# A change to a kernel

A Trainium2 kernel in Tile. Each change is traced through the code before it is run; then its result is given, and at the end why.

## The inputs

From the reference program:

~~~python
D_MODEL = 1024
BATCH = 1
SEQ = 256
DEPTH = 2
GRID_W = 64
CTX_LEN = 256
N_MOD = 9
RMS_EPS = 1e-6
GN_EPS = 1e-6
D_FF = 2816
NA_HEADS = 8
NA_HEAD_DIM = 64
NA_WIDTH = NA_HEADS * NA_HEAD_DIM
WIN_R = 8
WIN_C = 16
HY_WIDTH = D_MODEL - NA_WIDTH
HY_BANDS = 8
HY_EMB = 1 + 2 * HY_BANDS
HY_ORDER = 64
HY_TARGET = 1e-2
HY_FAST_PCT = 0.3
HY_SLOW_PCT = 1.5
EVEN_IN = 3 * NA_WIDTH + 3 * HY_WIDTH
EVEN_CAT = NA_WIDTH + HY_WIDTH
RET_HEADS = 4
RET_KEY_DIM = D_MODEL // RET_HEADS
RET_VAL_DIM = 2 * RET_KEY_DIM
RET_QK = RET_HEADS * RET_KEY_DIM
RET_V = RET_HEADS * RET_VAL_DIM
RET_IN = 2 * RET_QK + 2 * RET_V
RET_CHUNK = 128
ROPE_BASE = 10000.0
DEPTH_2 = 1
HEAD_DIM = 64
MIX_WIDTH = D_MODEL
N_HEADS = MIX_WIDTH // HEAD_DIM
N_HEADS_B = N_HEADS // 4
N_HEADS_A = N_HEADS - N_HEADS_B
WIDTH_A = N_HEADS_A * HEAD_DIM
WIDTH_B = N_HEADS_B * HEAD_DIM
DILATED_PATTERNS = ((128, 1), (512, 4), (2048, 16))
DIL_BLOCK = 128
MOBA_BLOCK = 256
MOBA_TOPK = 3
MOBA_QCHUNK = 64
def setup_inputs(seed=0):
    out = dict(first_inputs(seed))
    for name, value in second_inputs(seed + 1).items():
        if name != "x":
            out[name + "_2"] = value
    return out
def setup_inputs(seed=0):
    import zlib
    import numpy as np
    out = dict(_drawn_inputs(seed))
    spreads = {}
    factors = {'na_q_gain': 8.0,
     'na_k_gain': 8.0,
     'na_rpb': 8.0,
     'hy_conv_b': 8.0,
     'hy_fb1': 6.974,
     'hy_fb2': 6.078,
     'hy_fb3': 5.008,
     'hy_freq': 8.0,
     'g_out_b_2': 3.424,
     'g_cross_2': 8.0,
     'g_mem_2': 8.0,
     'g_ffn2_2': 3.884}
    for name, (base, spread) in spreads.items():
        noise = np.random.default_rng([zlib.crc32(name.encode()), seed]).standard_normal(out[name].shape)
        drawn = base * np.exp(spread * noise) if base else spread * noise
        out[name] = jnp.asarray(drawn.astype(out[name].dtype))
    for name, factor in factors.items():
        out[name] = (out[name] * factor).astype(out[name].dtype)
    return out
~~~

## The kernel

This version passes the check below. Parts that the changes do not touch are left out, as marked.

~~~python
from contextlib import ExitStack, nullcontext
from functools import partial
import numpy as np
import concourse.bass as bass
import concourse.tile as tile
from concourse import bacc as _bacc
from concourse import mybir
from concourse._compat import with_exitstack
FT = mybir.dt.float32
FR = mybir.dt.float32r
AF = mybir.ActivationFunctionType
OP = mybir.AluOpType
AX = mybir.AxisListType.X
S = 256
D = 1024
KT = 8
FF = 2816
NFF = 22
EPS = 1e-6
NEG = -1e30
GROUPS = ((0, 8), (8, 16), (16, 22))
def tables():
# ... lines 23 to 45 left out
    t["t_const"] = np.concatenate([
        np.eye(128),
        np.full((128, 1), 1 / 1024), np.full((128, 1), 1 / 768), np.full((128, 1), 1 / 256),
        np.tile(np.eye(32, 2), (4, 1))], 1)
    return {k: np.ascontiguousarray(v, dtype=np.float32) for k, v in t.items()}
def by_rows(a):
    return np.concatenate([a[..., :128, :128], a[..., 128:, :]], -1)
# ... lines 53 to 67 left out
def weights(a):
    def cut(w, n):
        k, m = w.shape
        return w.reshape(k // 128, 128, m // n, n).transpose(2, 1, 0, 3).reshape(m // n, 128, k // 128 * n)
    def cols(w, *spans):
        return np.concatenate([w[:, i:j] for i, j in spans], 1)
    out = {}
# ... lines 75 to 91 left out
WEIGHTS = ("ffn_a_in", "ffn_a_out", "ffn_b_in", "ffn_b_out", "even_in", "even_out", "ret_in", "ret_out", "w_ffn1_gu_2",
           "w_ffn1_down_2", "w_in_2", "w_out_2", "w_cq_2", "w_ckv_2", "w_co_2", "w_ffn2_gu_2", "w_ffn2_down_2")
LOW = -100
T5 = 8
VEC = (("c", 16), ("bmod0", 72), ("bmod1", 72), ("norm", 48), ("ffn1", 8), ("mix", 8), ("out_a", 6), ("out_b", 2),
       ("cross", 8), ("mem", 8), ("ffn2", 8), ("final", 8), ("convw", 36), ("convb", 12), ("hyd", 4), ("qk", 2),
       ("hyb", 4))
VECS = sum(n for _, n in VEC)
def layouts(a):
    cols = lambda *ks: np.concatenate([a[k].reshape(-1, 128).T for k in ks], 1)
# ... lines 102 to 107 left out
    v["qk"] = np.tile(np.concatenate([a["na_q_gain"], a["na_k_gain"]]).T, (2, 1))
# ... lines 109 to 115 left out
class Kernel:
    def __init__(self, ctx, tc, d):
        self.tc, self.nc, self.d = tc, tc.nc, d
        nc = self.nc
        self.cp = ctx.enter_context(tc.tile_pool(name="cp", bufs=1))
        self.stp = ctx.enter_context(tc.tile_pool(name="stp", bufs=6))
        self.wp = ctx.enter_context(tc.tile_pool(name="wp", bufs=11))
        self.hp = ctx.enter_context(tc.tile_pool(name="hp", bufs=16))
        self.gp = ctx.enter_context(tc.tile_pool(name="gp", bufs=20))
        self.fp = ctx.enter_context(tc.tile_pool(name="fp", bufs=8))
        self.tp = ctx.enter_context(tc.tile_pool(name="tp", bufs=2))
        self.mp = ctx.enter_context(tc.tile_pool(name="mp", bufs=1))
        self.ap = ctx.enter_context(tc.tile_pool(name="accp", bufs=2))
        self.sp = ctx.enter_context(tc.tile_pool(name="sp", bufs=4))
        self.pp = ctx.enter_context(tc.tile_pool(name="pp", bufs=2, space=bass.MemoryType.PSUM))
        self.dp = ctx.enter_context(tc.tile_pool(name="dp", bufs=1, space=bass.MemoryType.DRAM))
        cst = self.cp.tile([128, 133], FT, name="cst")
        nc.sync.dma_start(cst, d["t_const"])
        vec = self.cp.tile([128, VECS], FT, name="vec")
# ... lines 135 to 143 left out
        self.mhalf = self.cp.tile([128, 16], FT, name="mhalf")
        nc.gpsimd.memset(self.mhalf, -0.5)
        self.x = [self.cp.tile([128, 512], FT, name=f"x{k}") for k in range(KT)]
# ... lines 147 to 151 left out
        self.rate = 0
    def settle(self):
        if self.later:
            self.later.pop(0)()
    def fill(self, n=1):
        for _ in range(min(n, len(self.queue))):
            self.queue.pop(0)()
    def ps(self, tag):
        return self.pp.tile([128, 512], FT, name="p" + tag, tag="p" + tag)
    def t(self, tag, dt=FT, bufs=2):
        return self.tp.tile([128, 512], dt, name="t" + tag, tag="t" + tag, bufs=bufs)
    def g(self, dt=FT):
        return self.gp.tile([128, 512], dt, name="g", tag="g")
    def f(self, dt=FT):
        return self.fp.tile([128, 512], dt, name="f", tag="f")
    def h(self, dt=FT):
        return self.hp.tile([128, 512], dt, name="h", tag="h")
    def small(self, n, tag="n"):
        bufs = 6 if tag == "l" else 4
        return self.sp.tile([128, 16], FT, name="s" + tag, tag="s" + tag, bufs=bufs)[:, :n]
    def split(self, src, hi, lo):
        self.nc.scalar.activation(hi, src, AF.Copy)
        self.nc.vector.tensor_sub(lo, src, hi.bitcast(FT))
    def pair(self, alloc, n):
        if n == 512:
            return alloc(FR), alloc(FR)
        a = alloc(FR)
        return a[:, :256], a[:, 256:]
    def stage(self):
        return self.stp.tile([128, 1024], FT, name="st", tag="st")
    def w(self, dt=FR):
        return self.wp.tile([128, 1024], dt, name="w", tag="w")
    def wide(self, *srcs):
        n = sum(src.shape[-1] for src in srcs)
        st, o = self.stage()[:, :n], 0
        for src in srcs:
            self.nc.sync.dma_start(st[:, o:o + src.shape[-1]], src)
            o += src.shape[-1]
        pair = self.w()[:, :n], self.w()[:, :n]
        self.split(st, *pair)
        return pair
    def wblock(self, src, n=128):
        return [t.rearrange("p (k n) -> p k n", n=n) for t in self.wide(src)]
    def wblocks(self, w, b0):
        return [self.wblock(w[b]) for b in (b0, b0 + 1)]
    def wblocks_at(self, w, cg):
        return self.wblocks(w, 2 * cg)
    def mm3(self, out, lh, ll, rh, rl, start, stop):
        mm = self.nc.tensor.matmul
        mm(out, ll, rh, start=start, stop=False, skip_group_check=True)
        mm(out, lh, rl, start=False, stop=False, skip_group_check=True)
        return mm(out, lh, rh, start=False, stop=stop, skip_group_check=True)
    def mm4(self, out, lhsT, rhs, start=True, stop=True):
        return self.nc.tensor.matmul(out, lhsT, rhs, start=start, stop=stop, skip_group_check=True)
    def vectors(self):
# ... lines 207 to 209 left out
        self.gain = {k: v[k] for k in ("ffn1", "mix", "out_a", "out_b", "cross", "mem", "ffn2", "final")}
        self.convw = v["convw"].rearrange("p (a n) -> p a n", a=3)
        self.convb, self.hyd, self.hyb = v["convb"], v["hyd"], v["hyb"]
        self.cs = self.cp.tile([128, 8, 32], FT, name="cs")
        nc.gpsimd.memset(self.cs, 0.0)
        nc.scalar.activation(self.cs[:, :, 0:2], v["c"].rearrange("p (s k) -> p k s", s=2), AF.Silu)
        self.modv = [self.cp.tile([128, 72, 2], FT, name=f"modv{l}") for l in range(2)]
        self.modA = [self.cp.tile([128, 3, 8, 2], FT, name=f"modA{l}") for l in range(2)]
        self.gate = [self.cp.tile([128, 3, 8, 2], FT, name=f"gate{l}") for l in range(2)]
        self.half = self.cp.tile([128, 1], FT, name="half")
        nc.gpsimd.memset(self.half, 0.5)
        self.one = self.cp.tile([128, 1], FT, name="one")
        nc.gpsimd.memset(self.one, 1.0)
        self.qkg = self.cp.tile([128, 2], FT, name="qkg")
        nc.vector.tensor_scalar(self.qkg[:, 0:1], v["qk"][:, 0:1], 0.125, None, op0=OP.mult)
        nc.vector.tensor_scalar(self.qkg[:, 1:2], v["qk"][:, 1:2], 1.0, None, op0=OP.mult)
    def spread_c(self):
        nc = self.nc
        self.cb = [self.cp.tile([128, 1024], FT, name=f"cb{s}") for s in range(2)]
        for t, k in zip(self.cb, ("c", "c_ctx")):
            src = self.d[k]
            nc.sync.dma_start(t, bass.AP(tensor=src.tensor, offset=src.offset, ap=[[0, 128], [1, 1024]]))
            nc.scalar.activation(t, t, AF.Silu)
    def mod_steps(self, l, chs):
        return [partial(self.mod_part, l, ch, b) for ch in chs for b in range(8)]
    def mod_part(self, l, ch, b):
        nc = self.nc
        S = 1 if l == 1 and ch >= 5 else 2
        v = self.modv[l][:, 8 * ch:8 * ch + 8, :S]
        n = 8 * ch + b
        st = self.stage()
        nc.sync.dma_start(st, self.d["l_mod"][72 * l + n - 16])
        with self.tc.high_priority(LOW):
            for s in range(S):
                nc.vector.tensor_tensor_reduce(
                    out=self.mp.tile([128, 1024], mybir.dt.bfloat16, name="junk", tag="junk"), in0=st, in1=self.cb[s], scale=1.0,
# ... lines 246 to 255 left out
    def sq_add(self, key, src, first):
        nc = self.nc
        n = src.shape[-1]
        if first:
            self.acc[key] = self.ap.tile([128, 256], FT, name="acc", tag="acc")
            nc.scalar.activation(self.acc[key][:, :n], src, AF.Square)
        else:
            q = self.t("3")[:, :n]
            nc.scalar.activation(q, src, AF.Square)
            nc.vector.tensor_add(self.acc[key][:, :n], self.acc[key][:, :n], q)
    def rstd_sums(self, key, width):
        nc = self.nc
        acc = self.acc.pop(key)
        pb = self.ps("d")
        for u in range(2):
            self.mm4(pb[:, 256 + u:257 + u], acc[:, 128 * u:128 * u + 128], self.inv[width])
        ms = self.small(2)
        nc.vector.tensor_scalar(ms, pb[:, 256:258], EPS, None, op0=OP.add)
        rs = self.small(2)
        nc.gpsimd.tensor_tensor(rs, ms, self.mhalf[:, :2], op=OP.pow)
        return rs, pb
    def rstd_spread(self, rs, pb):
        for u in range(2):
            self.nc.tensor.transpose(pb[:, 128 * u:128 * u + 128], rs[:, u:u + 1].to_broadcast([128, 128]), self.ident)
        return pb[:, :256]
    def rstd_rows(self, key, width):
        rs, pb = self.rstd_sums(key, width)
        return rs, self.rstd_spread(rs, pb)
    def load_rows(self, key, src):
        nc = self.nc
        st = [self.stage() for _ in range(2)]
# ... lines 287 to 297 left out
        return st
    def norm_apply(self, src, A, B, pb, hi, lo):
        nc = self.nc
        t = self.t("4")[:, :256]
        nc.vector.scalar_tensor_tensor(t, src, A, pb, op0=OP.mult, op1=OP.mult)
        if B is None:
            self.split(t, hi, lo)
        else:
            nc.scalar.activation(hi, t, AF.Identity, bias=B)
            nc.vector.scalar_tensor_tensor(lo, t, B, hi.bitcast(FT), op0=OP.add, op1=OP.subtract)
    def alloc_h(self, n):
        return [self.pair(self.h, n) for _ in range(KT)]
    def first_norm(self, wi):
        nc = self.nc
        w = self.d["l_mod0"]
        hs = self.alloc_h(512)
        ws = []
        def load(q):
            sv = []
            for k in range(KT):
                v = self.f() if q == 2 else self.g()
                nc.sync.dma_start(v, w[q, :, k])
                sv.append(v)
            return sv
        def product(q):
            pm[q] = self.ps("c")
            for k in range(KT):
                g = 32 * (k % 4)
                last = self.mm4(pm[q][g:g + 32, :], self.cs[:, k, :], svs[q][k], k < 4, k >= 4)
            return last
# ... lines 328 to 347 left out
        def part(k):
            for j in range(2):
                for p, i in zip(pss[j], range(2)):
                    wh, wl = ws[2 * (k // 4) + i]
                    o = 512 * j + 128 * (k % 4)
                    last = self.mm3(p, wh[:, o:o + 128], wl[:, o:o + 128], hs[k][0], hs[k][1], k == 0, k == KT - 1)
            return last
        def weights(k0):
            ks = slice(128 * k0, 128 * k0 + 512)
            ws.extend(self.wide(wi[b][:, ks], wi[b + 1][:, ks]) for b in (0, NFF))
# ... lines 358 to 362 left out
        pss = [(self.ps("a"), self.ps("b")) for _ in range(2)]
        pbs = [self.rstd_spread(self.rs.pop(("x", s)), self.ps("d")) for s in range(2)]
        pm = {}
        last = None
        def do(f, *a):
            nonlocal last
            with self.tc.issue_after(last.ins) if last else nullcontext():
                last = f(*a)
        for q in range(4):
# ... lines 372 to 380 left out
    def norm_mod(self, l, j, ns, alloc=None):
        hs = []
        alloc = alloc or (lambda: self.alloc_h(256 * ns))
        def part(s):
            if s >= ns:
                return []
            if not hs:
                hs.extend(alloc())
            sl = slice(256 * s, 256 * s + 256)
            hold = []
            def sums():
                hold.extend(self.rstd_sums(("x", s), 1024))
            def apply():
                pb = self.rstd_spread(*hold)
                for k in range(KT):
                    self.norm_apply(self.x[k][:, sl], self.modA[l][:, j, k, s:s + 1],
                                    self.modv[l][:, 24 * j + k, s:s + 1], pb, hs[k][0][:, sl], hs[k][1][:, sl])
            return [sums, apply]
        return hs, part
    def scaled(self, src, gain, hi, lo):
        nc = self.nc
        nc.scalar.activation(hi, src, AF.Copy, scale=gain)
        nc.vector.scalar_tensor_tensor(lo, src, gain, hi.bitcast(FT), op0=OP.mult, op1=OP.subtract)
    def late_rstd(self, key, width):
        rs, pb = self.rstd_rows(key, width)
        rb = self.g()[:, :256]
        self.nc.vector.tensor_copy(rb, pb)
        return rs, rb
    def norm_late(self, gain):
        hs = self.alloc_h(256)
        for k in range(KT):
            self.scaled(self.x[k][:, :256], gain[:, k:k + 1], *hs[k])
        out = []
        def sums():
            out.extend(self.rstd_sums(("x", 0), 1024))
        def spread():
            rb = self.g()[:, :256]
            self.nc.vector.tensor_copy(rb, self.rstd_spread(*out))
            out[1] = rb
        self.later = [sums, spread]
        return hs, out
    def load_x(self, s):
        nc = self.nc
        src = self.d["x"][0] if s == 0 else self.d["ctx"][0]
        st = self.load_rows(("x", s), src)
        sl = slice(256 * s, 256 * s + 256)
        for k in range(KT):
            pt = self.ps("ab"[k % 2])
            for u in range(2):
                nc.tensor.transpose(pt[:, 128 * u:128 * u + 128], st[u][:, 128 * k:128 * k + 128], self.ident)
            if k % 2:
                nc.scalar.activation(self.x[k][:, sl], pt[:, :256], AF.Copy)
            else:
                nc.vector.tensor_copy(self.x[k][:, sl], pt[:, :256])
    def residual(self, cg, s, pss, gate, final):
        nc = self.nc
        for i, p in enumerate(pss):
            c = 2 * cg + i
            xs = self.x[c][:, 256 * s:256 * s + 256]
            nc.vector.scalar_tensor_tensor(xs, p, gate(c, s), xs, op0=OP.mult, op1=OP.add)
            if final:
                self.sq_add(("x", s), xs, c == 0)
    def project_out(self, load, kts, rhs, ns, gate, final=True, after=None, tag="c"):
        def product(ws, cg, s0, n, pss, between=None):
            for c, (wh, wl) in enumerate(ws):
                for k in range(kts):
                    rh, rl = rhs(k)
                    self.mm3(pss[c][:, :n], wh[:, k, :], wl[:, k, :], rh[:, s0:s0 + n], rl[:, s0:s0 + n],
                             k == 0, k == kts - 1)
                if c == 0 and between:
                    between()
        split = ns == 2 and final
        for cg in range(1 if split else 4):
            ws = load(cg)
            self.fill(self.rate)
            pss = [self.ps(tag) for _ in range(2)]
            product(ws, cg, 0, 256 * ns, pss)
            for s in range(ns):
                self.residual(cg, s, [p[:, 256 * s:256 * s + 256] for p in pss], gate, final)
        if split:
            wss = []
            for cg in (1, 2, 3):
                wss.append(load(cg))
                if cg < 3:
                    self.fill(self.rate)
# ... lines 466 to 474 left out
        elif final and after:
            for f in after(0):
                f()
    def ffn(self, hs, wi, wo, ns, gate, rb=None, after=None, first=None):
        nc = self.nc
        n = 256 * ns
        down = None
        for gi, (f0, f1) in enumerate(GROUPS):
            crate = self.rates[gi][0] if self.rates else 0
            prod = []
            for c in range(f0, f1, 2):
                done = first if c == 0 else None
                if not done:
                    ws = [[self.wblock(wi[b + j]) for b in (c, NFF + c)] for j in range(2)]
                self.fill(crate)
                pss = done or [(self.ps("a"), self.ps("b")) for _ in range(2)]
                groups = [[0], [1]] if (ns == 2 and c == 0 and not done) else [list(range(ns))]
                prods = [self.pair(self.g, n) for _ in range(2)]
                if ns == 1 and c == 0:
                    for ks in (range(6), range(6, KT)):
                        for j in range(2):
                            for p, (wh, wl) in zip(pss[j], ws[j]):
                                for k in ks:
                                    self.mm3(p[:, :256], wh[:, k, :], wl[:, k, :], hs[k][0], hs[k][1],
                                             k == 0, k == KT - 1)
                                if (j, p is pss[j][0]) in ((0, False), (1, True)):
                                    self.settle()
                for segs in groups:
                    sl = slice(256 * segs[0], 256 * segs[-1] + 256)
                    for j in range(2):
                        for p, (wh, wl) in zip(pss[j], ws[j]) if not done and (ns == 2 or c) else ():
                            for k in range(KT):
                                self.mm3(p[:, sl], wh[:, k, :], wl[:, k, :], hs[k][0][:, sl], hs[k][1][:, sl],
                                         k == 0, k == KT - 1)
                            if j == 0 and segs == [0] and ns == 2:
                                self.settle()
                        s = self.t("1")
                        m = self.t("2")
                        if rb is None:
                            nc.scalar.activation(s[:, sl], pss[j][0][:, sl], AF.Silu)
                            nc.vector.tensor_mul(m[:, sl], s[:, sl], pss[j][1][:, sl])
                        else:
                            nc.vector.tensor_mul(s[:, sl], pss[j][0][:, sl], rb[1])
                            nc.scalar.activation(s[:, sl], s[:, sl], AF.Silu)
                            nc.vector.tensor_mul(m[:, sl], pss[j][1][:, sl], rb[1])
                            nc.vector.tensor_mul(m[:, sl], m[:, sl], s[:, sl])
                        self.split(m[:, sl], prods[j][0][:, sl], prods[j][1][:, sl])
                prod += prods
                if down:
                    self.rate = down[0]
                    down[1]()
                    down = None
            down = self.rates[gi][1] if self.rates else 0, partial(
                self.project_out, lambda cg, f0=f0, f1=f1: [self.wblock(wo[2 * cg + c][:, 128 * f0:128 * f1])
                                                            for c in range(2)],
                f1 - f0, lambda k, prod=prod: prod[k], ns, gate, final=f1 == NFF, after=after)
        self.rate = down[0]
        down[1]()
    def mod_gate(self, l, j):
        return lambda c, s: self.gate[l][:, j, c, s:s + 1]
    def hyena_filter(self):
# ... lines 536 to 561 left out
        add, sub = [], []
# ... lines 563 to 579 left out
        self.spec = self.dp.tile([4, 128, 512], FT, name="spec")
# ... lines 581 to 588 left out
    def spectrum(self, p, cs, r, src, even):
        for i in range(2):
            o = 256 * r + 128 * i
            self.mm4(p, cs[:, o:o + 128], src[i], i == 0, i == 1)
            if i == 0:
                self.nc.scalar.activation(even, p, AF.Copy)
    def upper(self, r, even, p):
        if r == 0:
            self.nc.vector.scalar_tensor_tensor(even, even, 2.0, p, op0=OP.mult, op1=OP.subtract)
        else:
            self.nc.vector.scalar_tensor_tensor(even, even, -2.0, p, op0=OP.mult, op1=OP.add)
    def proj_tok(self, hs, w, units, evac, tags="a"):
        ws = [self.wblock(w[:, 1024 * i:1024 * i + 1024], 512) for i in range(4)]
        for u in units:
            p = self.ps(tags[u % len(tags)])
            us = slice(128 * u, 128 * u + 128)
            if u == 1:
                self.settle()
            for k in range(KT):
                if u == 0 and k == 4:
                    self.settle()
                wh, wl = ws[k // 2]
                self.mm3(p, hs[k][0][:, us], hs[k][1][:, us], wh[:, k % 2], wl[:, k % 2], k == 0, k == KT - 1)
            evac(u, p)
    def proj_feat(self, hs, w, b0, sl, evac):
        for j, (wh, wl) in enumerate(self.wblocks(w, b0)):
            p = self.ps("a")
            for k in range(KT):
                self.mm3(p[:, sl], wh[:, k, :], wl[:, k, :], hs[k][0][:, sl], hs[k][1][:, sl], k == 0, k == KT - 1)
            evac(j, p[:, sl])
    def proj_pair(self, hs, w, items):
        ws = [self.wblocks(w, b0) for b0, _ in items]
        ps = [[self.ps(t)[:, :256] for _ in range(2)] for t in "ab"]
        for ks in (range(6), range(6, KT)):
            for i in range(2):
                for j, (wh, wl) in enumerate(ws[i]):
                    for k in ks:
                        self.mm3(ps[i][j], wh[:, k, :], wl[:, k, :], *hs[k], k == 0, k == KT - 1)
                    if k < 6 and i + j == 1:
                        self.settle()
        for i, (_, evac) in enumerate(items):
            for j in range(2):
                evac(j, ps[i][j])
    def even_mixer(self, hs):
        nc, d = self.nc, self.d
        w, wt = d["wf_even_in"], d["wt_even_in"]
        qT = [self.g() for _ in range(4)]
        kT = [self.g() for _ in range(4)]
        vt = [self.g() for _ in range(4)]
        pend = []
        def qk_evac(dst, gi):
            def f(u, p):
                if len(pend) == 3:
                    pend.pop(0)()
                q = self.t("1")
                nc.scalar.activation(q, p, AF.Square)
                ss = self.small(8, "q")
                nc.vector.tensor_reduce(ss, q.rearrange("p (h e) -> p h e", h=8), axis=AX, op=OP.add)
                nc.vector.tensor_scalar(ss, ss, 1.0 / 64, EPS, op0=OP.mult, op1=OP.add)
                rs = self.small(8, "q")
                nc.gpsimd.tensor_tensor(rs, ss, self.mhalf[:, :8], op=OP.pow)
                n = self.t("5", bufs=T5)
                nc.vector.tensor_tensor(n.rearrange("p (h e) -> p h e", h=8), p.rearrange("p (h e) -> p h e", h=8),
                                        rs[:, :, None].to_broadcast([128, 8, 64]), op=OP.mult)
                pend.append(lambda: turn(dst, gi, u, n))
            return f
        def turn(dst, gi, u, n):
            pt = self.ps("d")
            for j in range(4):
                nc.tensor.transpose(pt[:, 128 * j:128 * j + 128], n[:, 128 * j:128 * j + 128], self.ident)
            for j in range(4):
                nc.vector.tensor_scalar(dst[j][:, 128 * u:128 * u + 128], pt[:, 128 * j:128 * j + 128],
                                        self.qkg[:, gi:gi + 1], None, op0=OP.mult)
        def v_evac(u, p):
            nc.scalar.activation(vt[u], p, AF.Copy)
        self.proj_tok(hs, wt[2], range(4), v_evac)
        self.proj_tok(hs, wt[0], range(4), qk_evac(qT, 0), tags="ab")
        self.proj_tok(hs, wt[1], range(4), qk_evac(kT, 1), tags="ab")
        x0, z = {}, {}
        def conv(ch, p):
            i, j = divmod(ch, 4)
            c = self.t("2") if i == 2 else self.f()
            nc.scalar.activation(c, p, AF.Identity, scale=self.convw[:, 1, ch:ch + 1], bias=self.convb[:, ch:ch + 1])
            for s in range(2):
                a = 256 * s
                nc.vector.scalar_tensor_tensor(c[:, a + 1:a + 256], p[:, a:a + 255], self.convw[:, 0, ch:ch + 1],
                                               c[:, a + 1:a + 256], op0=OP.mult, op1=OP.add)
                nc.vector.scalar_tensor_tensor(c[:, a:a + 255], p[:, a + 1:a + 256], self.convw[:, 2, ch:ch + 1],
                                               c[:, a:a + 255], op0=OP.mult, op1=OP.add)
            return c
        full = slice(0, 512)
        keep = {}
        def x1_evac(j, p):
            keep[j] = conv(4 + j, p)
        def v2_evac(j, p):
            v = conv(8 + j, p)
            z[j] = keep[j]
            nc.vector.tensor_mul(z[j], v, z[j])
        def x0_evac(j, p):
            x0[j] = conv(j, p)
        def project(b0, evac, jp):
            self.proj_feat(hs, w, b0 + 2 * jp, full, lambda j, p: evac(2 * jp + j, p))
        project(4, x1_evac, 0)
        while pend:
            pend.pop(0)()
        cat = {}
        heads = [(hh, slice(64 * hh, 64 * hh + 64)) for hh in range(2)]
        def lat_pair(j):
# ... lines 697 to 731 left out
            return po
        def ctx_pair(j, po):
            PTs = []
            ps = [self.ps("b").rearrange("p (a n) -> p a n", a=2) for _ in range(2)]
# ... lines 736 to 776 left out
        def forward(s):
# ... lines 778 to 789 left out
            Y = []
# ... lines 791 to 829 left out
    def decay_consts(self):
# ... lines 831 to 837 left out
        ab = self.small(8, "l")
        nc.vector.tensor_tensor(ab, lg, neg, op=OP.min)
# ... lines 840 to 842 left out
        nc.gpsimd.tensor_tensor(e, base, ab, op=OP.pow)
# ... lines 844 to 857 left out
        mn = self.small(8, "l")
        nc.vector.tensor_scalar(mn, lg, 0.0, None, op0=OP.min)
        self.lg = self.cp.tile([128, 24], FT, name="lg")
# ... lines 861 to 863 left out
    def retention(self, hs, after):
        nc, d = self.nc, self.d
        w, wt, wo = d["wf_ret_in"], d["wt_ret_in"], d["wf_ret_out"]
        both, lat = slice(0, 512), slice(0, 256)
# ... lines 868 to 873 left out
        nc.sync.dma_start(ij, d["t_ij"].rearrange("(a p) n -> p a n", p=128))
        def rotate(dst, p, j, scale):
            sw = self.t("1")[:, :256]
            nc.scalar.activation(sw[0:64], p[64:128], AF.Copy)
            nc.scalar.activation(sw[64:128], p[0:64], AF.Copy)
            nc.vector.scalar_tensor_tensor(dst, p, scale, rope[0][:, j, :], op0=OP.mult, op1=OP.mult)
            nc.vector.scalar_tensor_tensor(sw, sw, scale, rope[1][:, j, :], op0=OP.mult, op1=OP.mult)
            nc.vector.tensor_add(dst, dst, sw)
        def project_q(h):
            q = self.f().rearrange("p (a n) -> p a n", a=2)
            def q_evac(j, p):
                rotate(q[:, j, :], p, j, 1.0)
            self.proj_feat(hs, w, 2 * h, lat, q_evac)
            return q
        def project_k(h):
            k = [self.f() for _ in range(2)]
            def k_evac(j, p):
                rotate(k[j][:, :256], p[:, :256], j, 0.0625)
                nc.scalar.activation(k[j][:, 256:], p[:, 256:], AF.Copy, scale=0.0625)
            self.proj_feat(hs, w, 8 + 2 * h, both, k_evac)
            return k
        def project_v(h):
            v = [(self.g(FR), self.g(FR)) for _ in range(4)]
            def v_evac(u, p):
                self.split(p, *v[u])
            self.proj_tok(hs, wt[h], range(4), v_evac)
            return v
        def project_g(h):
            gs = [self.f() for _ in range(2)]
            def g_evac(u, p):
                nc.scalar.activation(gs[u], p, AF.Silu)
            self.proj_tok(hs, wt[4 + h], range(2), g_evac)
            return gs
# ... lines 907 to 937 left out
        def values(sd, v, gs):
            ys = []
            for qt in range(2):
# ... lines 941 to 949 left out
                ve = self.small(1, "q")
                nc.vector.tensor_scalar(ve, mv[:, 1:2], EPS, None, op0=OP.add)
                rs = self.small(1, "q")
                nc.gpsimd.tensor_tensor(rs, ve, self.mhalf[:, :1], op=OP.pow)
                y = self.t("5", bufs=T5)
                nc.vector.tensor_scalar(y, po, mv[:, 0:1], rs, op0=OP.subtract, op1=OP.mult)
                nc.vector.tensor_mul(y, y, gs[qt])
                ys.append(y)
            return ys
        def turn(ys):
            ch = [self.g(FR).rearrange("p (a n) -> p a n", a=2) for _ in range(2)]
            cl = [self.g(FR).rearrange("p (a n) -> p a n", a=2) for _ in range(2)]
            for qt in range(2):
                qs = slice(128 * qt, 128 * qt + 128)
                pt = self.ps("d").rearrange("p (b n) -> p b n", b=4)
                for b in range(4):
                    nc.tensor.transpose(pt[:, b, :], ys[qt][:, 128 * b:128 * b + 128], self.ident)
                for b in range(2):
                    self.split(pt[:, 2 * b:2 * b + 2, :], ch[b][:, :, qs], cl[b][:, :, qs])
            return ch, cl
        def out(h, ys):
            ch, cl = turn(ys)
            def load(cg):
                pair = [t.rearrange("p (c k n) -> p c k n", c=2, k=4) for t in self.wide(wo[h, cg])]
                return [[t[:, c] for t in pair] for c in range(2)]
            self.project_out(load, 4, lambda k: (ch[k // 2][:, k % 2, :], cl[k // 2][:, k % 2, :]),
                             1, self.mod_gate(1, 1), final=h == 3, after=after)
        q, gs = project_q(0), project_g(0)
        k, v = project_k(0), project_v(0)
        for h in range(4):
# ... lines 980 to 986 left out
                v, gs = project_v(h + 1), project_g(h + 1)
            if h == 2:
                late = ys
                continue
            if h == 3:
                out(2, late)
                self.norm_mem()
                self.mem_piece(0)
            out(h, ys)
    def mix(self, hs, norm):
        nc, d = self.nc, self.d
        w, wt = d["wf_w_in_2"], d["wt_w_in_2"]
        lat = slice(0, 256)
        qT = [self.g().rearrange("p (a n) -> p a n", a=2) for _ in range(4)]
        kT = [self.g().rearrange("p (a n) -> p a n", a=2) for _ in range(4)]
        vt = [[self.g() for _ in range(2)] for _ in range(2)]
        for i in range(4):
            def q_evac(j, p):
                nc.vector.scalar_tensor_tensor(qT[i][:, j, :], p, 0.125, norm[1], op0=OP.mult, op1=OP.mult)
            def k_evac(j, p):
                nc.vector.tensor_mul(kT[i][:, j, :], p, norm[1])
            items = (2 * i, q_evac), (8 + 2 * i, k_evac)
            if i == 0:
                self.proj_pair(hs, w, items)
            else:
                for b0, f in items:
                    self.proj_feat(hs, w, b0, lat, f)
        def v_evac(b):
            def f(u, p):
                nc.scalar.activation(vt[u][b], p, AF.Copy, scale=norm[0][:, u:u + 1])
            return f
        for b in range(2):
            self.proj_tok(hs, wt[b], range(2), v_evac(b))
        lca = self.g()
        nc.sync.dma_start(lca[:, :384], d["t_lca"])
        cat = []
        for i in range(8):
            po = self.ps("c")[:, :256]
            PTs = []
            bts, ps = [], [self.ps("b") for _ in range(2)]
            for hh in range(2):
                h = 2 * i + hh
                bt = self.h()
                nc.sync.dma_start(bt[:, :384], d["l_rel"][h])
                if h < 12:
                    nc.gpsimd.tensor_tensor(bt[:, :384], bt[:, :384], lca[:, :384], op=OP.add)
                bts.append(bt)
            for qs, ks, o in ((slice(0, 128), slice(0, 128), slice(0, 128)),
                              (slice(128, 256), slice(0, 256), slice(128, 384))):
                for hh in range(2):
                    hp = slice(64 * hh, 64 * hh + 64)
                    self.mm4(ps[hh][:, o], qT[i // 2][hp, i % 2, qs], kT[i // 2][hp, i % 2, ks])
            for p, bt in zip(ps, bts):
                s = self.t("4")
                mx = self.small(4, "a")
                sm = self.small(4, "a")
                for qt, (a, b) in enumerate(((0, 128), (128, 384))):
                    nc.vector.tensor_tensor_reduce(out=s[:, a:b], in0=p[:, a:b], in1=bt[:, a:b], scale=1.0,
                                                   scalar=-3e38, op0=OP.add, op1=OP.max, accum_out=mx[:, qt:qt + 1])
                nc.vector.tensor_scalar(mx[:, 2:4], mx[:, 0:2], -1.0, None, op0=OP.mult)
                for qt, (a, b) in enumerate(((0, 128), (128, 384))):
                    nc.scalar.activation(s[:, a:b], s[:, a:b], AF.Exp, bias=mx[:, 2 + qt:3 + qt],
                                         accum_out=sm[:, qt:qt + 1])
                nc.vector.reciprocal(sm[:, 2:4], sm[:, 0:2])
                for qt, (a, b) in enumerate(((0, 128), (128, 384))):
                    nc.vector.tensor_scalar(s[:, a:b], s[:, a:b], sm[:, 2 + qt:3 + qt], None, op0=OP.mult)
                pt = self.ps("d")
                for j in range(3):
                    nc.tensor.transpose(pt[:, 128 * j:128 * j + 128], s[:, 128 * j:128 * j + 128], self.ident)
                PT = self.t("5", bufs=T5)
                nc.scalar.activation(PT[:, :384], pt[:, :384], AF.Copy)
                PTs.append(PT)
            for u, o in ((0, 0), (1, 128)):
                for hh in range(2):
                    h = 2 * i + hh
                    self.mm4(po[64 * hh:64 * hh + 64, o:256], vt[u][h // 8][:, 64 * (h % 8):64 * (h % 8) + 64],
                             PTs[hh][:, 256 * u:256 + 128 * u], u == 0, u == 1)
            if i % 2 == 0:
                og = self.g()
            o = og[:, 256 * (i % 2):256 * (i % 2) + 256]
            nc.scalar.activation(o, po, AF.Copy)
            self.sq_add("oa" if i < 6 else "ob", o, i in (0, 6))
            cat.append(o)
        for i in self.pieces[:]:
            self.mem_piece(i)
        out, rbs = [], []
        for i in range(8):
            out.append(self.pair(self.h, 256))
            g0, n = ("out_a", i) if i < 6 else ("out_b", i - 6)
            self.scaled(cat[i], self.gain[g0][:, n:n + 1], *out[i])
        for key, width in (("oa", 768), ("ob", 256)):
            rbs.append(self.late_rstd(key, width)[1])
        w = d["wf_w_out_2"]
        for cg in range(4):
            for c, (wh, wl) in enumerate(self.wblocks(w, 2 * cg)):
                p = self.ps("c")
                for r0, r1, o in ((0, 6, 0), (6, 8, 256)):
                    for k in range(r0, r1):
                        self.mm3(p[:, o:o + 256], wh[:, k, :], wl[:, k, :], *out[k], k == r0, k == r1 - 1)
                xs = self.x[2 * cg + c][:, 0:256]
                for b in range(2):
# ... lines 1088 to 1091 left out
    def load_mem(self):
        nc, d = self.nc, self.d
        st = self.load_rows("mem", d["mem_2"][0])
        xm = [self.g().rearrange("p (a n) -> p a n", a=2) for _ in range(4)]
        for k in range(KT):
            pt = self.ps("d")
            for u in range(2):
                nc.tensor.transpose(pt[:, 128 * u:128 * u + 128], st[u][:, 128 * k:128 * k + 128], self.ident)
            nc.vector.tensor_copy(xm[k // 2][:, k % 2, :], pt[:, :256])
        self.xm = xm
    def norm_mem(self):
        xm = self.xm
        hs = self.alloc_h(256)
        pb = self.rstd_spread(self.rs.pop("mem"), self.ps("d"))
        for k in range(KT):
            self.norm_apply(xm[k // 2][:, k % 2, :], self.gain["mem"][:, k:k + 1], None, pb, *hs[k])
        self.mem = hs
        self.mk, self.mv, self.pieces = {}, {}, list(range(6))
    def mem_piece(self, i):
        nc = self.nc
        self.pieces.remove(i)
        if i < 4:
            self.mk[i] = self.f().rearrange("p (a n) -> p a n", a=2)
            def evac(j, p):
                nc.scalar.activation(self.mk[i][:, j, :], p, AF.Copy)
            self.proj_feat(self.mem, self.d["wf_w_ckv_2"], 2 * i, slice(0, 256), evac)
        else:
            for u in range(2):
                self.mv[u, i - 4] = self.f()
            def evac(u, p):
                nc.scalar.activation(self.mv[u, i - 4], p, AF.Copy)
            self.proj_tok(self.mem, self.d["wt_w_ckv_2"][i - 4], range(2), evac)
    def cross(self, hs, norm):
        nc, d = self.nc, self.d
        lat = slice(0, 256)
        cat = []
        qs = [self.g().rearrange("p (a n) -> p a n", a=2) for _ in range(4)]
        def q_evac(h):
            def f(j, p):
                nc.vector.scalar_tensor_tensor(qs[h][:, j, :], p, 0.0625, norm[1], op0=OP.mult, op1=OP.mult)
            return f
        def probs(h):
            q = qs[h]
            p = self.ps("b").rearrange("p (a n) -> p a n", a=2)
            for qt in range(2):
                for j in range(2):
                    self.mm4(p[:, qt, :], q[:, j, 128 * qt:128 * qt + 128], self.mk[h][:, j, :], j == 0, j == 1)
            mx = self.small(2, "a")
            nc.vector.tensor_reduce(mx, p, axis=AX, op=OP.max, negate=True)
            s = self.t("4").rearrange("p (a n) -> p a n", a=2)
            sm = self.small(4, "a")
            for qt in range(2):
                nc.scalar.activation(s[:, qt, :], p[:, qt, :], AF.Exp, bias=mx[:, qt:qt + 1],
                                     accum_out=sm[:, qt:qt + 1])
            nc.vector.reciprocal(sm[:, 2:4], sm[:, 0:2])
            for qt in range(2):
                nc.vector.tensor_scalar(s[:, qt, :], s[:, qt, :], sm[:, 2 + qt:3 + qt], None, op0=OP.mult)
            return s
        def values(h, s):
            pt = self.ps("d").rearrange("p (a n) -> p a n", a=2)
            for qt in range(2):
                for k in range(2):
                    nc.tensor.transpose(pt[:, k, 128 * qt:128 * qt + 128], s[:, qt, 128 * k:128 * k + 128], self.ident)
            PT = self.t("5", bufs=T5).rearrange("p (a n) -> p a n", a=2)
            nc.scalar.activation(PT, pt, AF.Copy)
            for j in range(2):
                po = self.ps("a")[:, :256]
                for k in range(2):
                    o = 256 * (h % 2) + 128 * j
                    self.mm4(po, self.mv[k, h // 2][:, o:o + 128], PT[:, k, :], k == 0, k == 1)
                r = self.pair(self.g, 256)
                self.split(po, *r)
                cat.append(r)
        self.proj_pair(hs, d["wf_w_cq_2"], [(0, q_evac(0)), (2, q_evac(1))])
        prev = None
        for h in range(4):
            if h < 2:
                self.proj_feat(hs, d["wf_w_cq_2"], 2 * h + 4, lat, q_evac(h + 2))
            s = probs(h)
            if h:
                values(h - 1, prev)
            prev = s
        values(3, prev)
        return cat
    def finish(self):
        nc = self.nc
        ot = [[self.g() for _ in range(2)] for _ in range(2)]
        pts = {}
        for k in range(KT):
            t = self.t("4")[:, :256]
            nc.scalar.activation(t, self.x[k][:, :256], AF.Copy, scale=self.gain["final"][:, k:k + 1])
            for u in range(2):
                if k % 4 == 0:
                    pts[u, k // 4] = self.ps("a" if u else "b")
                nc.tensor.transpose(pts[u, k // 4][:, 128 * (k % 4):128 * (k % 4) + 128], t[:, 128 * u:128 * u + 128],
                                    self.ident)
        rs, _ = self.rstd_rows(("x", 0), 1024)
        for b in range(2):
            for u in range(2):
                if u:
                    nc.scalar.activation(ot[u][b], pts[u, b], AF.Copy, scale=rs[:, u:u + 1])
                else:
                    nc.vector.tensor_scalar(ot[u][b], pts[u, b], rs[:, u:u + 1], None, op0=OP.mult)
                nc.sync.dma_start(self.d["out"][0, 128 * u:128 * u + 128, 512 * b:512 * b + 512], ot[u][b])
def phases(K):
    d = K.d
# ... lines 1198 to 1203 left out
    K.rates = ((3, 1), (4, 1), (5, 1))
# ... lines 1205 to 1207 left out
    K.queue += K.mod_steps(0, (8,)) + [K.decay_consts] + K.mod_steps(1, range(9))
    cat = K.even_mixer(h1)
    h2, f2 = K.norm_mod(0, 2, 2, lambda: [(K.h(FR), K.f(FR)) for _ in range(KT)])
    K.rate = 0
    K.project_out(partial(K.wblocks_at, d["wf_even_out"]), 8, lambda k: cat[k], 2, K.mod_gate(0, 1), after=f2, tag="a")
    K.rates = ((3, 1), (3, 1), (3, 1))
    h3, f3 = K.norm_mod(1, 0, 2)
    K.ffn(h2, d["wf_ffn_b_in"][0], d["wf_ffn_b_out"][0], 2, K.mod_gate(0, 2), after=f3)
    h4, f4 = K.norm_mod(1, 1, 2)
    K.ffn(h3, d["wf_ffn_a_in"][1], d["wf_ffn_a_out"][1], 2, K.mod_gate(1, 0), after=f4)
    assert not K.queue
    K.rates = ()
    h5, f5 = K.norm_mod(1, 2, 1)
    K.retention(h4, f5)
    K.mem_piece(1)
    K.mem_piece(2)
    K.ffn(h5, d["wf_ffn_b_in"][1], d["wf_ffn_b_out"][1], 1, K.mod_gate(1, 2))
    block2(K)
def block2(K):
    d = K.d
    half = lambda c, s: K.half
    one = lambda c, s: K.one
    hs, norm = K.norm_late(K.gain["ffn1"])
    K.ffn(hs, d["wf_w_ffn1_gu_2"], d["wf_w_ffn1_down_2"], 1, half, norm)
    hs, norm = K.norm_late(K.gain["mix"])
    K.mix(hs, norm)
    hs, norm = K.norm_late(K.gain["cross"])
    cat = K.cross(hs, norm)
    K.project_out(partial(K.wblocks_at, d["wf_w_co_2"]), 8, lambda k: cat[k], 1, one)
    hs, norm = K.norm_late(K.gain["ffn2"])
    K.ffn(hs, d["wf_w_ffn2_gu_2"], d["wf_w_ffn2_down_2"], 1, half, norm)
    K.finish()
@with_exitstack
def body(ctx: ExitStack, tc, d):
    K = Kernel(ctx, tc, d)
    phases(K)
INPUTS = ("x", "c", "ctx", "c_ctx", "w_mod", "b_mod", "norm_gain", "ffn_a_in", "ffn_a_out", "ffn_b_in", "ffn_b_out",
# ... lines 1245 to 1249 left out
PACKED = ("w_mod", "b_mod", "norm_gain", "hy_conv_w", "hy_conv_b", "hy_bias", "g_out_a_2", "g_out_b_2", "g_ffn1_2",
          "g_mix_2", "g_cross_2", "g_mem_2", "g_ffn2_2", "g_final_2", "na_q_gain", "na_k_gain", "hy_fb1", "hy_fb2",
          "hy_fb3", "hy_freq")
def kernel(**inputs):
    import concourse.tile as _tile
    from concourse.bass_utils import run_bass_kernel_spmd as _run
    nc = _bacc.Bacc("TRN2", target_bir_lowering=False, num_devices=1, dynamic_dma_scratch_size=1024)
    arrays, d = {}, {}
    host = {name: np.ascontiguousarray(inputs[name]) for name in INPUTS}
# ... lines 1259 to 1262 left out
    for name, a in host.items():
        a = np.ascontiguousarray(a)
        arrays[f"in_{name}_dram"] = a
        d[name] = nc.dram_tensor(f"in_{name}_dram", a.shape, mybir.dt.from_np(a.dtype), kind="ExternalInput").ap()
    d["out"] = nc.dram_tensor("out_0_dram", (1, S, D), FT, kind="ExternalOutput").ap()
# ... lines 1268 to 1272 left out
~~~

## The check

Each version is built for the chip and then run in the instruction-level simulator with its race detector on. The run must end, and the outputs must be finite and agree with the reference within bounds. A version can fail by a data race, a semaphore race, a deadlock, NaN or inf, wrong values, a read of memory that it has not written, or a refusal by the build. The simulator fills memory that was never written with NaN and refuses most reads of bytes that still belong to an earlier tile. Tile gives a tile its slot at its first write; tiles of one tag take their slots in the order in which the code first writes them, while other ready work may be reordered; a deadlock over slots is found when the kernel is built.

## Change 1, to the kernel above

~~~diff
--- before.py
+++ after.py
@@ -406,7 +406,7 @@
         rb = self.g()[:, :256]
         self.nc.vector.tensor_copy(rb, pb)
         return rs, rb
-    def norm_late(self, gain):
+    def norm_late(self, gain, q=False):
         hs = self.alloc_h(256)
         for k in range(KT):
             self.scaled(self.x[k][:, :256], gain[:, k:k + 1], *hs[k])
@@ -414,8 +414,11 @@
         def sums():
             out.extend(self.rstd_sums(("x", 0), 1024))
         def spread():
-            rb = self.g()[:, :256]
-            self.nc.vector.tensor_copy(rb, self.rstd_spread(*out))
+            rb = self.g()[:, :512 if q else 256]
+            pb = self.rstd_spread(*out)
+            self.nc.vector.tensor_copy(rb[:, :256], pb)
+            if q:
+                self.nc.vector.tensor_scalar(rb[:, 256:], pb, 0.125, None, op0=OP.mult)
             out[1] = rb
         self.later = [sums, spread]
         return hs, out
@@ -996,56 +999,72 @@
     def mix(self, hs, norm):
         nc, d = self.nc, self.d
         w, wt = d["wf_w_in_2"], d["wt_w_in_2"]
-        lat = slice(0, 256)
-        qT = [self.g().rearrange("p (a n) -> p a n", a=2) for _ in range(4)]
-        kT = [self.g().rearrange("p (a n) -> p a n", a=2) for _ in range(4)]
         vt = [[self.g() for _ in range(2)] for _ in range(2)]
-        for i in range(4):
-            def q_evac(j, p):
-                nc.vector.scalar_tensor_tensor(qT[i][:, j, :], p, 0.125, norm[1], op0=OP.mult, op1=OP.mult)
-            def k_evac(j, p):
-                nc.vector.tensor_mul(kT[i][:, j, :], p, norm[1])
-            items = (2 * i, q_evac), (8 + 2 * i, k_evac)
-            if i == 0:
-                self.proj_pair(hs, w, items)
-            else:
-                for b0, f in items:
-                    self.proj_feat(hs, w, b0, lat, f)
-        def v_evac(b):
-            def f(u, p):
-                nc.scalar.activation(vt[u][b], p, AF.Copy, scale=norm[0][:, u:u + 1])
-            return f
-        for b in range(2):
-            self.proj_tok(hs, wt[b], range(2), v_evac(b))
         lca = self.g()
         nc.sync.dma_start(lca[:, :384], d["t_lca"])
-        cat = []
-        for i in range(8):
-            po = self.ps("c")[:, :256]
-            PTs = []
-            bts, ps = [], [self.ps("b") for _ in range(2)]
-            for hh in range(2):
-                h = 2 * i + hh
+        def bias(i):
+            bts = []
+            for h in (2 * i, 2 * i + 1):
                 bt = self.h()
                 nc.sync.dma_start(bt[:, :384], d["l_rel"][h])
                 if h < 12:
                     nc.gpsimd.tensor_tensor(bt[:, :384], bt[:, :384], lca[:, :384], op=OP.add)
                 bts.append(bt)
-            for qs, ks, o in ((slice(0, 128), slice(0, 128), slice(0, 128)),
-                              (slice(128, 256), slice(0, 256), slice(128, 384))):
-                for hh in range(2):
-                    hp = slice(64 * hh, 64 * hh + 64)
-                    self.mm4(ps[hh][:, o], qT[i // 2][hp, i % 2, qs], kT[i // 2][hp, i % 2, ks])
+            return bts
+        def v_evac(b):
+            def f(u, p):
+                nc.scalar.activation(vt[u][b], p, AF.Copy, scale=norm[0][:, u:u + 1])
+            return f
+        def first_v():
+            ws = [self.wblock(wt[0][:, 1024 * i:1024 * i + 1024], 512) for i in range(4)]
+            ps = [self.ps(t) for t in "ab"]
+            for ks in (range(6), range(6, KT)):
+                for u in range(2):
+                    us = slice(128 * u, 128 * u + 128)
+                    for k in ks:
+                        wh, wl = ws[k // 2]
+                        self.mm3(ps[u], hs[k][0][:, us], hs[k][1][:, us], wh[:, k % 2], wl[:, k % 2], k == 0,
+                                 k == KT - 1)
+                    if k < 6:
+                        self.settle()
+            for u in range(2):
+                v_evac(0)(u, ps[u])
+        def project(i):
+            p = self.ps("a")
+            for j, b in enumerate((8 + i, i)):
+                wh, wl = self.wblock(w[b])
+                for k in range(KT):
+                    self.mm3(p[:, 256 * j:256 * j + 256], wh[:, k, :], wl[:, k, :], *hs[k], k == 0, k == KT - 1)
+            t = self.t("1")
+            nc.vector.tensor_mul(t, p, norm[1])
+            own = [self.g(FR) for _ in range(2)]
+            swap = self.g(FR)
+            for hh, o in enumerate(own):
+                hp, op = slice(64 * hh, 64 * hh + 64), slice(64 - 64 * hh, 128 - 64 * hh)
+                nc.scalar.activation(o[hp], t[hp], AF.Copy)
+                nc.vector.tensor_sub(o[op], t[hp], o[hp].bitcast(FT))
+                cols = slice(256 * hh, 256 * hh + 256)
+                nc.sync.dma_start(swap[hp, cols].bitcast(FT), o[op, 0:256].bitcast(FT))
+                nc.sync.dma_start(swap[op, cols].bitcast(FT), o[hp, 0:256].bitcast(FT))
+            return own, swap
+        cat = []
+        def attend(i, own, swap, bts):
+            po = self.ps("c")[:, :256]
+            PTs = []
+            ps = [self.ps("b") for _ in range(2)]
+            for hh in range(2):
+                for q0, k1, o in ((256, 128, 0), (384, 256, 128)):
+                    for n, keys in enumerate((own[hh][:, 0:k1], swap[:, 256 * hh:256 * hh + k1])):
+                        self.mm4(ps[hh][:, o:o + k1], own[hh][:, q0:q0 + 128], keys, n == 0, n == 1)
             for p, bt in zip(ps, bts):
                 s = self.t("4")
-                mx = self.small(4, "a")
+                mn = self.small(2, "a")
                 sm = self.small(4, "a")
                 for qt, (a, b) in enumerate(((0, 128), (128, 384))):
-                    nc.vector.tensor_tensor_reduce(out=s[:, a:b], in0=p[:, a:b], in1=bt[:, a:b], scale=1.0,
-                                                   scalar=-3e38, op0=OP.add, op1=OP.max, accum_out=mx[:, qt:qt + 1])
-                nc.vector.tensor_scalar(mx[:, 2:4], mx[:, 0:2], -1.0, None, op0=OP.mult)
+                    nc.vector.tensor_tensor_reduce(out=s[:, a:b], in0=p[:, a:b], in1=bt[:, a:b], scale=-1.0,
+                                                   scalar=3e38, op0=OP.add, op1=OP.min, accum_out=mn[:, qt:qt + 1])
                 for qt, (a, b) in enumerate(((0, 128), (128, 384))):
-                    nc.scalar.activation(s[:, a:b], s[:, a:b], AF.Exp, bias=mx[:, 2 + qt:3 + qt],
+                    nc.scalar.activation(s[:, a:b], s[:, a:b], AF.Exp, bias=mn[:, qt:qt + 1], scale=-1.0,
                                          accum_out=sm[:, qt:qt + 1])
                 nc.vector.reciprocal(sm[:, 2:4], sm[:, 0:2])
                 for qt, (a, b) in enumerate(((0, 128), (128, 384))):
@@ -1062,13 +1081,22 @@
                     self.mm4(po[64 * hh:64 * hh + 64, o:256], vt[u][h // 8][:, 64 * (h % 8):64 * (h % 8) + 64],
                              PTs[hh][:, 256 * u:256 + 128 * u], u == 0, u == 1)
             if i % 2 == 0:
-                og = self.g()
-            o = og[:, 256 * (i % 2):256 * (i % 2) + 256]
+                cat.append(self.g())
+            o = cat[-1][:, 256 * (i % 2):256 * (i % 2) + 256]
             nc.scalar.activation(o, po, AF.Copy)
             self.sq_add("oa" if i < 6 else "ob", o, i in (0, 6))
-            cat.append(o)
-        for i in self.pieces[:]:
-            self.mem_piece(i)
+        bts = [bias(i) for i in range(3)]
+        first_v()
+        qk = [project(i) for i in range(2)]
+        for i in range(8):
+            if i + 2 < 8:
+                qk.append(project(i + 2))
+            attend(i, *qk[i], bts[i])
+            if i + 3 < 8:
+                bts.append(bias(i + 3))
+            if i == 1:
+                self.proj_tok(hs, wt[1], range(2), v_evac(1))
+        cat = [c[:, 256 * i:256 * i + 256] for c in cat for i in range(2)]
         out, rbs = [], []
         for i in range(8):
             out.append(self.pair(self.h, 256))
@@ -1219,8 +1247,8 @@
     K.rates = ()
     h5, f5 = K.norm_mod(1, 2, 1)
     K.retention(h4, f5)
-    K.mem_piece(1)
-    K.mem_piece(2)
+    for i in K.pieces[:]:
+        K.mem_piece(i)
     K.ffn(h5, d["wf_ffn_b_in"][1], d["wf_ffn_b_out"][1], 1, K.mod_gate(1, 2))
     block2(K)
 def block2(K):
@@ -1229,7 +1257,7 @@
     one = lambda c, s: K.one
     hs, norm = K.norm_late(K.gain["ffn1"])
     K.ffn(hs, d["wf_w_ffn1_gu_2"], d["wf_w_ffn1_down_2"], 1, half, norm)
-    hs, norm = K.norm_late(K.gain["mix"])
+    hs, norm = K.norm_late(K.gain["mix"], True)
     K.mix(hs, norm)
     hs, norm = K.norm_late(K.gain["cross"])
     cat = K.cross(hs, norm)
~~~

### Trace

1. The diff, hunk by hunk.
- `norm_late` gains `q`. `rb` becomes [128,512] of tag g: columns 0:256 hold rstd, columns 256:512 hold 0.125·rstd, both read from PSUM tag pd.
- `mix` head: qT and kT (8 g tiles) go. `lca` (g) moves first. New `bias` (tag h), `first_v` (pa, pb, tags w and st), `project` (pa, t1, three g tiles of FR, four SBUF-to-SBUF DMAs) and `attend` (pc, pb, FR matmuls, min in place of max).
- `mix` tail: `cat` holds tiles and is cut afterwards. The driver loop is new. The `mem_piece` loop goes.
- `phases`: all remaining `mem_piece` calls run before the layer-1 `ffn` (tags f, pa, w).
- `block2`: `q=True` for mix.

2. Is `norm` filled before its first read? `first_v` has `if k < 6: self.settle()` after each u. With ks=range(6), k ends at 5: u=0 runs `sums`, u=1 runs `spread`. With ks=range(6,8), k=7 and nothing is called. `v_evac(0)` reads `norm[0]` afterwards, and `project(0)` reads `norm[1]` later still. The accumulation groups sit in separate banks pa and pb, and `sums` uses pd. Both reads follow their writes.

3. Values in `project`. j=0 takes block 8+i (keys, formerly `8 + 2 * i` plus j) into columns 0:256. j=1 takes block i into 256:512. `norm[1]` carries 0.125 only in 256:512, the query half. The second group's `start` clears the bank's written-bits after the first group has ended, and it leaves the data alone. `t` is [128,512] = [k|q].

4. Values of the split product. For hh=0: `own[0][0:64]` = hi and `own[0][64:128]` = lo. `swap[0:64,0:256]` = k_lo and `swap[64:128,0:256]` = k_hi. The first matmul gives q_hi·k_hi + q_lo·k_lo, and the second q_hi·k_lo + q_lo·k_hi, which is the full product. For hh=1 the halves are mirrored in both operands, columns 256:512, with the same sum. (q0,k1,o) = (256,128,0) and (384,256,128) match the old qs, ks, o. All 128 partitions of `swap` are written for both column halves. `tensor_sub(o[op], t[hp], o[hp])` has both inputs starting on the same partition. Only the output moves.

5. Softmax. With scale -1, s = -(p+bt) and mn = min = -max. Exp(-s + mn) = exp(x - max). This holds if `scale` multiplies the op0 result before the reduction. The Trainium skill does not say. A scale on the sum fits the signature.

6. Are the new operands legal? `mm4` now takes two FR operands over K=128, as `mm3` does. `own` is written as FR by ScalarE and VectorE. `swap` is written by `nc.sync.dma_start(swap[...].bitcast(FT), o[...].bitcast(FT))`. The Trainium skill, DMA: Bandwidth & Descriptors, states that a float32r destination always casts and needs GpSimd. Both sides here are viewed as FT, so this is a plain copy and legal on sync. The open point is that an FR matmul operand is now produced by an FT-typed write. Whether a check demands an FR producer, the Trainium skill does not say. This stays a risk of refusal, not a finding.

7. Tag h, bufs=16. `alloc_h(256)` calls `pair(self.h, 256)`, one tile per k, so 8 tiles per set. `self.mem` used to live until the end of mix. Now all pieces finish before the h5 `ffn`, so mix starts with `hs` alone: 8. `bias(0..2)` adds 6, giving 14. After attend(0), `bias(3)` adds 2 while bts[0] is released by attend(0)'s reduce: at most 14, or 16 if release lags. `hs` is last read in project(7) at trip i=5. The final `out` takes 8 more once bts and hs are done. During `mem_piece` the live sets are mem 8 + h5 8 = 16, the state that the old `mem_piece(1)` and `(2)` had. No overrun.

8. Tag f, bufs=8. mk[0..3] is 4 tiles and mv is 2×2 = 4, total 8, held until `cross`. Does anything take f between the move and cross? `ffn` with ns=1 uses g, t1, t2 and w. `norm_mod(1,2,1)` and `norm_late` use h and g. `mix` uses no f. Retention's q, k and gs tiles are read out before `retention` returns. Exactly 8, so it fits. Lines of `retention` are left out.

9. Tag g, bufs=20, by first write. Live at entry: the ffn1 prods and rb are released once its down projection ends. `xm` ended in `norm_mem`. Mix writes lca (1), rb (2), vt[0][0] and vt[1][0] (4), project(0) (7), project(1) (10).
- i=0: project(2) 13. attend(0) frees 3 and adds cat: 11.
- i=1: project(3) 14, attend 11, vt[·][1] 13.
- i=2: 16, cat added: 14.
- i=3: 17, then 14; `bias(6)` has h=12, so lca was last read in `bias(5)` and is free: one less.
- i=4: 16, cat: 14. i=5: project(7) 17, rb freed.
- i=6, 7: the count falls. Four cat tiles plus two `late_rstd` tiles remain.
The peak is about 17 of 20. Slots come from a free pool, so long-lived tiles do not block rotation.

10. Can the sync queue close a cycle? The swap DMAs of project(i) wait on ScalarE and VectorE, which wait on matmuls, which need weight DMAs traced earlier. The bias DMAs come first and need h slots, which step 7 shows free (14). `bias(i+3)` needs at most attend(i) to finish, which depends only on earlier-traced DMAs. Tag w (11): `first_v` holds 8 tiles with all four blocks loadable. project(0) wants 4 more, the last after the last matmuls on one of first_v's blocks, which do not depend on it. Nothing waits backward.

11. PSUM tags, bufs=2. `first_v` takes one pa and one pb, freed by `v_evac`. `project` takes one pa, freed by `tensor_mul`. `attend` takes two pb, one pc and two pd in turn. `proj_tok` takes two pa in turn. Score matmuls now use full rows, so no row tiles share a bank. In `po`, u=0 starts columns 0:256 for each quadrant pair, and u=1 adds into 128:256. That code is unchanged.

12. Reads of vt and cat. attend(i) uses `vt[u][h // 8]`. Index 1 is first needed at i=4 and is written after i=1. `cat[-1]` is written in halves at even and odd i. The comprehension yields 8 slices in head order. Tag sa (bufs 4) has two tiles per head as before. t1 (bufs 2) is released by the split.

13. Weighing. No fault was found that is certain. Slots fit for h, f, g, w and PSUM, and the algebra matches. The riskiest new access is the FR matmul read of `swap`. It is fully written by the two `dma_start` lines per hh and ordered by Tile. What remains is a possible builder refusal over the FT-typed producer, and then the meaning of `scale=-1.0` in the reduce. The forecast is a pass.

Verdict before the run: it passes the check (chance of passing: 64 in 100).

### Result

The version passed the check. It also gave the right result on a Trainium2 chip.

## Why change 1 passed

A near version deadlocked:

~~~text
DeadlockException: Deadlock detected!
Tile h_18893 (needed by I-18894, InstDMACopy from kernel.py::1009) is waiting for a slot of tag 'h' (without tag= or offset=, a tile's tag is its name) of pool 'hp' (bufs=16); all of that tag's slots are held by h_13794, h_13795, h_13796, h_13797, h_13798, h_13799, h_13800, h_13801, h_18863, h_18864, h_18865, h_18866, h_18867, h_18868, h_18869, h_18870.
Tile pb_19353 (needed by I-19355, InstMatmult from kernel.py::205) is waiting for a slot of tag 'pb' (without tag= or offset=, a tile's tag is its name) of pool 'pp' (bufs=2); all of that tag's slots are held by pb_19222, pb_19223.
[cut]
~~~

From that version to this one:

~~~diff
--- before.py
+++ after.py
@@ -1098,6 +1098,4 @@
                 self.proj_tok(hs, wt[1], range(2), v_evac(1))
         cat = [c[:, 256 * i:256 * i + 256] for c in cat for i in range(2)]
-        for i in self.pieces[:]:
-            self.mem_piece(i)
         out, rbs = [], []
         for i in range(8):
@@ -1250,6 +1248,6 @@
     h5, f5 = K.norm_mod(1, 2, 1)
     K.retention(h4, f5)
-    K.mem_piece(1)
-    K.mem_piece(2)
+    for i in K.pieces[:]:
+        K.mem_piece(i)
     K.ffn(h5, d["wf_ffn_b_in"][1], d["wf_ffn_b_out"][1], 1, K.mod_gate(1, 2))
     block2(K)
~~~

The tightest place is tag h, pool `hp` with bufs=16. `norm_mem` leaves 8 h tiles in `self.mem`, held until the last `mem_piece` reads them. `norm_late` takes 8 more for `hs`, and the new `mix` begins with `bts = [bias(i) for i in range(3)]`, which needs 6 slots.

The near version kept `for i in self.pieces[:]: self.mem_piece(i)` at the end of `mix`. Its message shows a DMA write, I-18894, waiting for a slot of 'h' held by two runs of eight tiles, h_13794 to h_13801 and h_18863 to h_18870, likely `self.mem` and `hs`; the waiting tile is likely the first `bt`. `hs` is last read in `project(7)`, whose 'pa' slot comes behind evacuations into g tiles that are first written after the first `cat` tile, and `attend(0)` writes that `cat` tile only after its reduces have read `bts`; I-19355 likewise waits for a 'pb' slot that only a reduce reading `bt` frees.

This version has `for i in K.pieces[:]: K.mem_piece(i)` before the layer-1 `ffn`, so `mix` starts with 8 h tiles and `bias(0..2)` brings 14. The original kept the late loop safely because every projection of `hs` was traced before the first `bt`.

The rule comes from the message and the code: a first write needs a free slot of its tag, and when all of them are held, some holder must not depend on that write. The moved pieces fill tag f exactly, 4 + 4 of 8, and no printed line takes f before `cross`.

The trace in hindsight. The forecast was right. Step 7 decided it: the moved `mem_piece` loop frees the 8 `self.mem` tiles, so tag h holds 8 + 6 = 14 of 16. Step 9 is false from i=3: "17, then 14; ... one less" puts lca's release a trip late, since `bias(5)` is traced at i=2, and the later counts miss that `attend(3)` is the last reader of `vt[0][0]` and `vt[1][0]` (`h // 8` is 0 only up to head 7). Recounted: i=2 ends at 13; i=3 gives 16, then 11; i=4 gives 14, then 12; i=5 gives 15, not "project(7) 17". The peak is 16 of 20. The simulator and chip runs settle step 6 (FT-viewed DMA into FR `swap`) and step 5 (`scale=-1.0`), which rested on a guess from the signature. Step 8 rested partly on left-out lines of `retention` and `mix`.

To carry over. When a change moves a tag's first writes earlier in a phase, list every tile of that tag still held from earlier phases, find its last reader, and check that the count fits `bufs` without waiting for a holder that depends on the new write.
